# A change to a kernel

A Trainium2 kernel in Tile. Each change is traced through the code before it is run; then its result is given, and at the end why.

## The inputs

From the reference program:

~~~python
D_MODEL = 1024
BATCH = 1
SEQ = 1024
DEPTH = 2
GRID_W = 64
CTX_LEN = 256
HEAD_DIM = 64
D_CONV = 512
CONV_K = 31
NA_HEADS = 8
NA_MAX_ROWS = 8
NA_COLS = 16
WA_HEADS = 8
WA_KV_HEADS = 2
WA_WINDOW = 128
WA_BLOCK = 128
ROPE_BASE = 10000.0
EPS = 1e-6
D_NA = NA_HEADS * HEAD_DIM
D_WA = WA_HEADS * HEAD_DIM
D_WA_KV = WA_KV_HEADS * HEAD_DIM
SPLIT_SIZES = (2 * D_CONV, D_CONV, D_NA, D_NA, D_NA, D_NA, D_WA, D_WA_KV, D_WA_KV, D_WA, 3 * D_MODEL)
D_IN = sum(SPLIT_SIZES)
SPLIT_POINTS = tuple(int(v) for v in np.cumsum(SPLIT_SIZES)[:-1])
SPLIT_STARTS = (0,) + SPLIT_POINTS
kernel_name = 'hybrid_conv_natten_swa_prefix_dit_block'
_drawn_inputs = setup_inputs
def setup_inputs(seed: int = 0) -> dict:
    key = jax.random.key(seed)
    ks = jax.random.split(key, 24)
    L = DEPTH
    def nrm(k, shape, s):
        return jax.random.normal(k, shape, jnp.float32) * s
    return {
        'x': nrm(ks[0], (BATCH, SEQ, D_MODEL), 1.0),
        'c': nrm(ks[1], (BATCH, D_MODEL), 1.0),
        'ctx': nrm(ks[2], (BATCH, CTX_LEN, D_MODEL), 1.0),
        'c_ctx': nrm(ks[3], (D_MODEL,), 1.0),
        'norm_g': 1.0 + nrm(ks[4], (L, D_MODEL), 0.02),
        'w_ada': nrm(ks[5], (L, D_MODEL, 3 * D_MODEL), 0.5 * D_MODEL ** -0.5),
        'b_ada': nrm(ks[6], (L, 3 * D_MODEL), 0.02),
        'w_in': nrm(ks[7], (L, D_MODEL, D_IN), D_MODEL ** -0.5),
        'conv_w': nrm(ks[8], (L, CONV_K, D_CONV), CONV_K ** -0.5),
        'conv_b': nrm(ks[9], (L, D_CONV), 0.02),
        'cln_g': 1.0 + nrm(ks[10], (L, D_CONV), 0.02),
        'cln_b': nrm(ks[11], (L, D_CONV), 0.02),
        'w_proj_a': nrm(ks[12], (L, D_CONV, D_MODEL), D_CONV ** -0.5),
        'na_q_norm': 1.0 + nrm(ks[13], (L, HEAD_DIM), 0.02),
        'na_k_norm': 1.0 + nrm(ks[14], (L, HEAD_DIM), 0.02),
        'na_rpb': nrm(ks[15], (L, NA_HEADS, 2 * NA_MAX_ROWS - 1, 2 * NA_COLS - 1), 0.1),
        'w_proj_b': nrm(ks[16], (L, D_NA, D_MODEL), D_NA ** -0.5),
        'wa_q_norm': 1.0 + nrm(ks[17], (L, HEAD_DIM), 0.02),
        'wa_k_norm': 1.0 + nrm(ks[18], (L, HEAD_DIM), 0.02),
        'wa_sink': nrm(ks[19], (L, WA_HEADS), 1.0),
        'w_proj_c': nrm(ks[20], (L, D_WA, D_MODEL), D_WA ** -0.5),
        'w_o': nrm(ks[21], (L, D_MODEL, D_MODEL), D_MODEL ** -0.5),
    }
def setup_inputs(seed=0):
    import zlib
    import numpy as np
    out = dict(_drawn_inputs(seed))
    spreads = {}
    factors = {'ctx': 4.247,
     'norm_g': 8.0,
     'b_ada': 5.991,
     'conv_b': 8.0,
     'cln_g': 8.0,
     'cln_b': 8.0,
     'na_q_norm': 8.0,
     'na_k_norm': 8.0,
     'na_rpb': 8.0,
     'wa_q_norm': 8.0,
     'wa_k_norm': 8.0,
     'wa_sink': 8.0}
    for name, (base, spread) in spreads.items():
        noise = np.random.default_rng([zlib.crc32(name.encode()), seed]).standard_normal(out[name].shape)
        drawn = base * np.exp(spread * noise) if base else spread * noise
        out[name] = jnp.asarray(drawn.astype(out[name].dtype))
    for name, factor in factors.items():
        out[name] = (out[name] * factor).astype(out[name].dtype)
    return out
~~~

## The kernel

This version passes the check below. Parts that the changes do not touch are left out, as marked.

~~~python
from contextlib import ExitStack
import numpy as np
import concourse.bass as bass
import concourse.tile as tile
from concourse import mybir
from concourse._compat import with_exitstack
F32 = mybir.dt.float32
F32R = mybir.dt.float32r
I32 = mybir.dt.int32
AF = mybir.ActivationFunctionType
ALU = mybir.AluOpType
AX = mybir.AxisListType
PSUM = bass.MemoryType.PSUM
DRAM = bass.MemoryType.DRAM
L = 2
D = 1024
S = 1024
NC = 256
T = S + NC
EPS = 1e-6
# ... lines 21 to 27 stand in the diff
ORDER = ("u1", "u2", "u3", "u4", "g0", "u5", "g1", "g2", "g3")
WF = 4
RF = 2
# ... lines 31 to 37 stand in the diff
KC = 8
UW = 384
UC = 320
TAPS = 31
CPAD = 15
VP = 8
GROUPS = ((0, 512), (512, 512), (1024, 256))
@with_exitstack
def hybrid_block_kernel(
    ctx: ExitStack,
    tc: tile.TileContext,
    xT, cc, w_ada, b_ada, norm_g, wU, wG, wF, wP, wO,
    conv_w, conv_b, cln_g, cln_b,
    na_gain, wa_gain, na_bias, wa_sink, wa_mask, rope, ident_in,
    out,
    dbg=None,
    stop=None,
):
# ... lines 56 to 58 left out
    const = ctx.enter_context(tc.tile_pool(name="const", bufs=1))
    hpool = ctx.enter_context(tc.tile_pool(name="hpool", bufs=1))
    ps_mm = ctx.enter_context(tc.tile_pool(name="ps_mm", bufs=2, space=PSUM))
    ps_s = ctx.enter_context(tc.tile_pool(name="ps_s", bufs=1, space=PSUM))
    ps_t = ctx.enter_context(tc.tile_pool(name="ps_t", bufs=1, space=PSUM))
    ps_pv = ctx.enter_context(tc.tile_pool(name="ps_pv", bufs=1, space=PSUM))
    ps_tr = ctx.enter_context(tc.tile_pool(name="ps_tr", bufs=1, space=PSUM))
    dram = ctx.enter_context(tc.tile_pool(name="dram", bufs=1, space=DRAM))
    c_t = const.tile([128, KC, 2], F32, name="c_t")
    nc.sync.dma_start(out=c_t, in_=cc)
    ident = const.tile([128, 128], F32, name="ident")
    nc.sync.dma_start(out=ident, in_=ident_in)
    ones = const.tile([128, 128], F32, name="ones")
    nc.vector.memset(ones, 1.0)
    sc_t = const.tile([128, KC, 2], F32, name="sc_t")
    nc.scalar.activation(sc_t, c_t, AF.Tanh, scale=0.5)
    nc.vector.tensor_scalar(sc_t, sc_t, 0.5, 0.5, ALU.mult, ALU.add)
    nc.vector.tensor_tensor(sc_t, sc_t, c_t, ALU.mult)
    small = ctx.enter_context(tc.tile_pool(name="small", bufs=1))
    sp = ctx.enter_context(tc.tile_pool(name="sp", bufs=1))
    x1_d = dram.tile([KC, 128, T], F32, name="x1_d")
    glu_d = dram.tile([4, 128, T], F32, name="glu_d")
    cv_d = dram.tile([4, 128, T], F32, name="cv_d")
    mg_d = {br: dram.tile([KC, 128, T], F32, name=f"mg_{br}_d") for br in "abc"}
    act_d = {br: dram.tile([4, 128, T], F32, name=f"act_{br}_d") for br in "abc"}
    v_d = [[dram.tile([T, 256 if u < 4 else 128], F32, name=f"v_d{l}{u}") for u in range(6)] for l in range(L)]
    qk_d = [[dram.tile([T, 256 if u < 4 else UC], F32, name=f"qk_d{l}{u}") for u in range(6)] for l in range(L)]
    def dump(name, ap):
        if dbg is not None and name in dbg:
            nc.sync.dma_start(out=dbg[name], in_=ap)
    def rsqrt(pool, v, y, tag, bufs):
        shape = list(v.shape)
        a = pool.tile(shape, F32, tag=tag, bufs=bufs, name="rs_a")
        nc.vector.tensor_scalar(a.bitcast(I32), v.bitcast(I32), 1, None, ALU.logical_shift_right)
        nc.vector.tensor_scalar(y.bitcast(I32), a.bitcast(I32), -1, 0x5F3759DF - (1 << 31), ALU.mult, ALU.add)
        for _ in range(3):
            nc.vector.scalar_tensor_tensor(a, y, 0.5, v, ALU.mult, ALU.mult)
            nc.vector.tensor_tensor(a, a, y, ALU.mult)
            nc.vector.scalar_tensor_tensor(y, a, 1.5, y, ALU.subtract, ALU.mult)
    mods = []
    for l in range(L):
        m = const.tile([128, 24, 2], F32, name=f"mod{l}")
        mods.append(m)
    def load_layer_consts(l):
        t = {}
        def ld(nm, src, shape):
            t[nm] = const.tile(shape, F32, tag="lc_" + nm, bufs=2, name=f"lc_{nm}{l}")
            nc.sync.dma_start(out=t[nm], in_=src)
        ld("b_ada", b_ada[l], [128, 24])
        ld("norm_g", norm_g[l], [128, KC])
        yield t
        ld("conv_w", conv_w[l], [128, 4, TAPS])
        ld("conv_b", conv_b[l], [128, 4])
        ld("cln_g", cln_g[l], [128, 4])
        ld("cln_b", cln_b[l], [128, 4])
        ld("na_gain", na_gain[l], [128, 2])
        ld("sink", wa_sink[l], [128, 8])
        nc.vector.tensor_scalar(t["conv_b"], t["conv_b"], 2.0, None, ALU.mult)
        nc.vector.tensor_scalar(t["cln_g"], t["cln_g"], 0.25, None, ALU.mult)
        nc.vector.tensor_scalar(t["cln_b"], t["cln_b"], 0.5, None, ALU.mult)
        nc.vector.tensor_scalar(t["sink"], t["sink"], -1.0, None, ALU.mult)
        t["kg"] = const.tile([128, 1], F32, tag="lc_kg", bufs=2, name=f"kg{l}")
        nc.vector.scalar_tensor_tensor(
            t["kg"], t["na_gain"][:, 0:1], 0.125, t["na_gain"][:, 1:2], ALU.mult, ALU.mult
        )
    def ada_wide(l, lc, pool):
        src = w_ada[l].rearrange("(k p) n -> p k n", p=128)
        g = const.tile([128, KC, 2], F32, tag="gcol", name=f"gcol{l}")
        def turn(j0, row):
            pt = ps_tr.tile([128, 512], F32, tag="tr", name="ada_pt")
            for j in range(2):
                nc.tensor.transpose(pt[:, 2 * j:2 * j + 2], row[:, j * 128:(j + 1) * 128], ident[0:2, 0:2])
            nc.vector.tensor_tensor(
                mods[l][:, j0:j0 + 2, :], pt[:, 0:4].rearrange("p (j c) -> p j c", c=2),
                lc["b_ada"][:, j0:j0 + 2, None].to_broadcast([128, 2, 2]), ALU.add,
            )
            if j0 >= 8:
                gain_cols(l, lc, g, j0 - 8, 2)
        last = None
        for q in range(4):
            for j0 in (2 * q, 8 + 2 * q):
                ps = mm_tile("ada_ps")
                for k0 in range(0, KC, 4):
                    w = pool.tile([128, 4, 256], F32, tag="ada", bufs=6, name="w_ada_t")
                    nc.sync.dma_start(out=w, in_=src[:, k0:k0 + 4, j0 * 128:j0 * 128 + 256])
                    for k in range(4):
                        nc.tensor.matmul(
                            ps[0:2, 0:256], lhsT=sc_t[:, k0 + k, :], rhs=w[:, k, :],
                            start=(k0 + k == 0), stop=(k0 + k == KC - 1)
                        )
                row = pool.tile([2, 256], F32, tag="ada_r", bufs=2, name="ada_row")
                nc.vector.tensor_copy(row, ps[0:2, 0:256])
                if last is not None:
                    turn(*last)
# ... lines 153 to 190 stand in the diff
            lc["norm_g"][:, k0:k0 + nk, None].to_broadcast([128, nk, 2]), ALU.add, ALU.mult
        )
    def split_tiles(gi):
        n = GROUPS[gi][1]
        hh = hpool.tile([128, KC, n], F32R, tag=f"hh{gi}", name=f"hh{gi}")
        hl = hpool.tile([128, KC, n], F32R, tag=f"hl{gi}", name=f"hl{gi}")
        return hh, hl
    class Norm:
        def __init__(self, gi, pool):
            self.gi, self.pool, self.n = gi, pool, GROUPS[gi][1]
            self.acc = pool.tile([128, 544], F32, tag=("cva", "cvr")[gi % 2], bufs=(CVA, 1)[gi % 2], name="sqa")[:, 0:self.n]
        def add(self, x, k):
            if k == 0:
                nc.scalar.activation(self.acc, x, AF.Square)
                return
            sq = self.pool.tile([128, 512], F32, tag="t", bufs=3, name="sq")
            nc.scalar.activation(sq[:, 0:self.n], x, AF.Square)
            nc.vector.tensor_tensor(self.acc, self.acc, sq[:, 0:self.n], ALU.add)
        def steps(self, l, xt, g):
            n, gi, pool = self.n, self.gi, self.pool
            nb = n // 128
            ps = ps_tr.tile([128, 512], F32, tag="tr", name="ss_ps")
            for j in range(nb):
                nc.tensor.matmul(
                    ps[:, j:j + 1], lhsT=self.acc[:, j * 128:(j + 1) * 128], rhs=ones[:, 0:1], start=True, stop=True
                )
            v = small.tile([128, 4], F32, tag="nv", bufs=2, name="n_var")[:, 0:nb]
            r = small.tile([128, 4], F32, tag="nr", bufs=2, name="n_rstd")[:, 0:nb]
            nc.vector.tensor_scalar(v, ps[:, 0:nb], 1.0 / D, EPS, ALU.mult, ALU.add)
            rsqrt(small, v, r, "na", 2)
            dg = pool.tile([128, 512], F32, tag="t", bufs=3, name="diag")
            for j in range(nb):
                nc.gpsimd.tensor_scalar(dg[:, j * 128:(j + 1) * 128], ident, r[:, j:j + 1], 1.0, ALU.mult, ALU.mult)
            yield
            ps = ps_tr.tile([128, 512], F32, tag="tr", name="sr_ps")
            nc.tensor.matmul(ps[:, 0:n], lhsT=ones, rhs=dg[:, 0:n], start=True, stop=True)
            nc.scalar.activation(self.acc, ps[:, 0:n], AF.Copy)
# ... lines 228 to 231 left out
            for k in range(KC):
                nc.vector.tensor_tensor(xt[:, k, :], xt[:, k, :], self.acc, ALU.mult)
                nc.gpsimd.tensor_scalar(
                    xt[:, k, :], xt[:, k, :], g[:, k, ci:ci + 1], mods[l][:, k, ci:ci + 1], ALU.mult, ALU.add
# ... lines 236 to 239 left out
    def unit_weights(src, pa):
        n = src.shape[2]
        ws = []
        for k in range(KC):
            raw = pa.tile([128, UW], F32, tag="ru", bufs=RU, name="ru")
            nc.sync.dma_start(out=raw[:, 0:n], in_=src[:, k, :])
# ... lines 246 to 248 left out
            ws.append(w)
        return ws
    def wa_rope(v, t, pool, tab):
# ... lines 252 to 258 left out
        for e in range(2):
            cs, sn = tab[:, 8 if e else t, 0, :], tab[:, 8 if e else t, 1, :]
            nc.gpsimd.tensor_tensor(a1, vv[:, :, e], cs[:, None, None, :].to_broadcast(bc), ALU.mult)
            nc.gpsimd.tensor_tensor(a2, vv[:, :, e], sn[:, None, None, :].to_broadcast(bc), ALU.mult)
            nc.gpsimd.tensor_tensor(vv[:, :, e, 0], a1[:, :, 0], a2[:, :, 1], ALU.subtract)
            nc.gpsimd.tensor_tensor(vv[:, :, e, 1], a1[:, :, 1], a2[:, :, 0], ALU.add)
    def project_unit(l, u, h, pa, st, ws=None):
        na = u < 4
        nh = 4 if na else 5
        nqk = 64 * nh
        if ws is None:
# ... lines 270 to 275 left out
        late = []
        def send():
            while late:
                dst, src = late.pop(0)
                nc.sync.dma_start(out=dst, in_=src)
        for t in range(10):
# ... lines 282 to 285 left out
            c0 = 0 if full else (128 if na else 256)
# ... lines 287 to 313 left out
            nv = 2 if na else 1
            pv = ps[:, nqk:UW].rearrange("p (a d) -> p a d", d=64)
# ... lines 316 to 327 left out
        ps = ps_tr.tile([128, 512], F32, tag="tr", name="t_ps")
# ... lines 329 to 342 left out
    def build_head(l, st, u, pb, half, na, kload=None, qload=None, scale=None):
        rstd = st[u]
        nqt = 10 if l == 0 else 8
        src = qk_d[l][u].rearrange("(t p) c -> p t c", p=128)
        parts = []
        if kload:
# ... lines 349 to 359 left out
            def turn_k(gi):
# ... lines 361 to 363 left out
                ps, hi, lo = ordered(na, gi, ps[:, 0:n], kh, kl)
# ... lines 365 to 381 left out
        def turn_q(gi):
            o, n = GROUPS[gi]
            ps, hi, lo = ordered(na, gi, transposed(nmq, gi, na)[64 * half:64 * half + 64, 0:n], qt[0:64], qt[64:128])
# ... lines 385 to 388 left out
        for n, (norm, _, gi) in enumerate(parts):
# ... lines 390 to 436 left out
    def wa_tiles(l, head, st, lc, pb, hs, mask_t):
        kk, qt = hs["kk"], hs["qt"]
        src = v_d[l][4 + head // 4].rearrange("(t p) c -> p t c", p=128)
# ... lines 440 to 443 left out
        wv = st["wv"]
        dst = act_d["c"][head // 2][64 * (head % 2):64 * (head % 2) + 64]
        sink = lc["sink"][:, head:head + 1]
        for n2 in range(5 if l == 0 else 4):
            pair = [None, dst[:, n2 * 256:(n2 + 1) * 256].rearrange("p (g x) -> p g x", g=2), False]
            for i in range(2):
                n = 2 * n2 + i
                if n < 8:
                    b0, b1 = max(n - 1, 0), min(n + 2, 8)
                    w = (b1 - b0) * 128
                    for b in range(b0, b1):
                        if b not in wv:
                            wv[b] = pb.tile([128, 128], F32R, tag="vp", bufs=VP, name="wv")
# ... lines 457 to 467 left out
    class Tile:
# ... lines 469 to 473 left out
        def scores(self):
            w, pb, k0 = self.w, self.pb, self.b0 * 128
# ... lines 476 to 508 left out
        def turn(self):
# ... lines 510 to 513 left out
            self.pt = self.pb.tile([128, 5, 2, 128], F32R, tag="pt", bufs=2, name="pt")
# ... lines 515 to 517 left out
        def values(self):
            if self.idx == 0:
                self.pair[0] = new_pv()
            pv = self.pair[0][:, self.idx].rearrange("p b c -> p (b c)")
            for c in range(self.nch):
                nc.tensor.matmul(
                    pv, lhsT=self.vlist[c], rhs=self.pt[:, c].rearrange("p i q -> p (i q)"),
# ... lines 525 to 528 left out
    def combine(pv, dst, na, pb):
# ... lines 530 to 537 left out
        if na:
            o = o.rearrange("p g (i x) -> p i g x", i=2)
            b, e = [v.rearrange("p i (g x) -> p i g x", g=2) for v in (b, e)]
        nc.gpsimd.tensor_tensor(o, b, e, ALU.add)
        flush()
        unsent.append((dst, ob[0:64]))
    unsent = []
    def flush():
        while unsent:
            dst, src = unsent.pop()
            nc.sync.dma_start(out=dst, in_=src)
    def new_pv():
        t = ps_pv.tile([128, 512], F32, tag="pv", name="pv")
        return t.rearrange("p (a b c) -> p a b c", a=2, b=2)
    def load_w(src, pw, eng=nc.gpsimd):
        n = src.shape[1]
        raw = pw.tile([128, 4, 128], F32, tag="rf", bufs=RF, name="rf")
        nc.sync.dma_start(out=raw[:, 0:n, :], in_=src)
        w = pw.tile([128, 2, 4, 128], F32R, tag="wf", bufs=WF, name="wf")
# ... lines 557 to 559 left out
    def load_block(src, pw, eng=(nc.gpsimd, nc.gpsimd)):
        return chunks_of([load_w(src[:, 4 * i:4 * i + 4, :], pw, eng[i]) for i in range(2)])
    def run(gen):
        for _ in gen:
            pass
    class Fill:
        def __init__(self):
            self.items = []
            self.debt = 0.0
            self.done = set()
        def add(self, name, gen):
            self.items.append((name, gen))
        def pull(self, ns):
            self.debt += ns
            while self.debt > 0 and self.items:
                self.step()
            if not self.items:
                self.debt = 0.0
        def step(self):
            try:
                self.debt -= next(self.items[0][1])
            except StopIteration:
                self.done.add(self.items.pop(0)[0])
        def finish(self, name):
            while any(n == name for n, _ in self.items):
                self.step()
            self.debt = 0.0
# ... lines 587 to 598 left out
    def mm_tile(name):
        return ps_mm.tile([128, 512], F32, tag="mm", name=name)
    flip = [0]
    def s_tile(name):
        flip[0] ^= 1
        if flip[0]:
            return ps_s.tile([128, 1024], F32, tag="s", name=name)
        return ps_t.tile([128, 1024], F32, tag="t", name=name)
    def glu(l, c, h, pa, ngr):
        ws = unit_weights(wG[l, c], pa)
        yield SWITCH_NS
        for gi in range(ngr):
            o, n = GROUPS[gi]
            pg = mm_tile("glu_g")
            yield from product(lambda k, b: ws[k][:, b, 0:128], KC, h[gi], n, pg)
            yield 3 * max(n / 2.4, 107)
            pvv = mm_tile("glu_v")
            yield from product(lambda k, b: ws[k][:, b, 128:256], KC, h[gi], n, pvv)
            for i in range(0, n, 256):
                t = pa.tile([128, UC], F32, tag="stg", bufs=2, name="glu_t")[:, 0:256]
                nc.scalar.activation(t, pg[:, i:i + 256], AF.Tanh, scale=0.5)
# ... lines 620 to 639 stand in the diff
        odd = None
        for k in range(1, TAPS):
            tap = lc["conv_w"][:, c, k:k + 1]
# ... lines 643 to 698 stand in the diff
        yield from product(w, KC, h[gi], n, ps)
        nc.scalar.activation(t, ps[:, 0:n], AF.Tanh, scale=0.5)
        nc.vector.scalar_tensor_tensor(t, t, 1.0, ps[:, 0:n], ALU.add, ALU.mult)
        yield 3 * max(n / 2.4, 107)
    def gated(br, c, gi, t, ov, og):
        o, n = GROUPS[gi]
        a0, a1 = t, ov[:, 0:n]
        if br == "b" and gi < 2:
            a0 = a0.rearrange("p (r b c) -> p r b c", r=8, b=8)
            a1 = a1.rearrange("p (b r c) -> p r b c", b=8, r=8)
        nc.gpsimd.tensor_tensor(a0, a0, a1, ALU.mult)
        nc.scalar.activation(og[gi][0][:, c, :], t, AF.Copy)
        nc.gpsimd.tensor_tensor(og[gi][1][:, c, :], t, f32(og[gi][0][:, c, :]), ALU.subtract)
    def gated_tiles(po, ngr):
        og = []
        for gi in range(ngr):
            n = GROUPS[gi][1]
            og.append((
                po.tile([128, 4, n], F32R, tag=f"ogh{gi}", name=f"ogh{gi}"),
                po.tile([128, 4, n], F32R, tag=f"ogl{gi}", name=f"ogl{gi}"),
            ))
        return og
    I0 = {"a": 0, "b": 4, "c": 8}
    J0 = {"a": 12, "b": 20, "c": 28}
    class Pace:
        def __init__(self, gen, share):
            self.gen, self.share, self.credit = gen, share, 0.0
        def pull(self, ns):
            self.credit += ns * self.share
            while self.credit > 0:
                cost = next(self.gen, None)
                if cost is None:
                    self.credit = -1e12
                else:
                    self.credit -= cost
        def finish(self):
            run(self.gen)
    def along(gen, side):
# ... lines 737 to 749 stand in the diff
            for gi in range(ngr):
                o, n = GROUPS[gi]
                flip ^= 1
                ps = s_tile("mg_ps") if merges.wide and flip else mm_tile("mg_ps")
                yield from product(w, KC, h[gi], n, ps)
# ... lines 755 to 769 stand in the diff
            if c < 3:
                ws.append(load_block(wF[l, I0[br] + c + 1], pw))
            for gi in range(ngr):
                o, n = GROUPS[gi]
                ov = px.tile([128, 544], F32, tag="cv", bufs=1, name="ov")
                nc.sync.dma_start(out=ov[:, 0:n], in_=act_d[br][c][:, o:o + n])
# ... lines 776 to 782 stand in the diff
                wps.append(chunks_of([load_w(wP[l, pi, f + 2], pw)]))
            for gi in range(ngr):
# ... lines 785 to 791 stand in the diff
                    nc.vector.scalar_tensor_tensor(y[gi][:, f, :], t[:, 0:n], 1.0, pp[:, 0:n], ALU.add, ALU.mult)
                else:
                    nc.vector.scalar_tensor_tensor(t[:, 0:n], t[:, 0:n], 1.0, pp[:, 0:n], ALU.add, ALU.mult)
                    nc.gpsimd.tensor_tensor(y[gi][:, f, :], y[gi][:, f, :], t[:, 0:n], ALU.add)
    def output_pass(l, gi, y, ysp, pw, px, xsrc, norm=None, side=iter(()), ns=0):
        o, n = GROUPS[gi]
        ci = 1 if gi == 2 else 0
        for f in range(KC):
            w = load_block(wO[l, f], pw, (nc.gpsimd, nc.gpsimd if gi == 0 else nc.vector))
            xr = px.tile([128, 544], F32, tag="cv", bufs=1, name="xr")
            nc.sync.dma_start(out=xr[:, 0:n], in_=xsrc[f][:, o:o + n])
            ps = mm_tile("wo_ps")
            run(product(w, KC, ysp, n, ps))
            nc.vector.scalar_tensor_tensor(
                y[:, f, :], ps[:, 0:n], mods[l][:, 16 + f, ci:ci + 1], xr[:, 0:n], ALU.mult, ALU.add
            )
            dst = out if l == L - 1 else x1_d
            nc.sync.dma_start(out=dst[f][:, o:o + n], in_=y[:, f, :])
            if norm:
                norm.add(y[:, f, :], f)
            for _ in range(ns if f > 1 else 1):
                next(side, None)
    def sched():
        return tc.manual_schedule(engines={mybir.EngineType.PE})
    def attention(l, st, lc, pb, fill):
        need = {0: 0, 2: 1, 4: 2, 6: 3, 8: 4, 12: 5}
        info = [{} for _ in range(16)]
# ... lines 819 to 823 left out
        def build(i):
            if i in need:
                fill.finish(f"u{need[i]}")
            if i < 8:
                return na_build(l, i, st, lc, pb, info[i])
            return wa_build(l, i - 8, st, lc, pb, info[i])
        first = build(0)
        next(first)
        fill.pull(FIRST_NS)
        for _ in first:
            fill.pull(1500.0)
        last = []
        for i in range(16):
            nxt = None
            tiles = na_tiles(l, i, lc, pb, info[i], bias_t, mask_t) if i < 8 else wa_tiles(l, i - 8, st, lc, pb, info[i], mask_t)
            for n, tile_ in enumerate(tiles):
                tile_.scores()
                f = FILL_NS[l] * (0.6 if tile_.w == 0 else 1.0)
                fill.pull(f * 0.5)
                if len(last) > TL - 1:
                    last[-TL].turn()
# ... lines 845 to 847 left out
                if nxt is not None and (n == LOAD_AT or n > BUILD_AT[l][i % 2]):
                    next(nxt, None)
                fill.pull(f * 0.5)
# ... lines 851 to 853 left out
            if nxt is not None:
                run(nxt)
        for i in range(TL, 0, -1):
            last[-i].turn()
# ... lines 858 to 860 left out
    def advance(gen, tiles):
        for _ in range(KC * tiles):
            next(gen)
    ctx.enter_context(sched())
# ... lines 865 to 871 left out
    def side_pool(l, nm, left):
        return tc.tile_pool(name=f"{nm}{l}", bufs=1, reuse_waits="tile", side="left" if left == (l == 0) else "right")
    lcg = load_layer_consts(0)
    lc = next(lcg)
    spa = ExitStack()
    pa = spa.enter_context(side_pool(0, "pa", True))
    with side_pool(0, "st", False) as st:
        xs = {gi: st.tile([128, KC, GROUPS[gi][1]], F32, name=f"x{gi}") for gi in range(3)}
        def load_x(gi, parts):
            o, n = GROUPS[gi]
            for k in range(0, KC, KC // parts):
                e = k + KC // parts
                nc.sync.dma_start(out=xs[gi][:, k:e, :], in_=xT[k:e, :, o:o + n].rearrange("k p t -> p k t"))
        norms = {gi: Norm(gi, st) for gi in (0, 1)}
        for i, g in enumerate(ada_wide(0, lc, st)):
            if i == 0:
                load_x(0, 4)
            if i == 2:
                for k in range(KC):
                    norms[0].add(xs[0][:, k, :], k)
            if i == 3:
                step0 = norms[0].steps(0, xs[0], g)
            if i in (4, 5):
                next(step0)
# ... lines 896 to 899 left out
        run(lcg)
        run(step0)
        unit0 = project_unit(0, 0, h, pa, state, ws0)
        for gi in (1, 2):
            if gi == 2:
                norms[2] = Norm(2, st)
            for k in range(KC):
                norms[gi].add(xs[gi][:, k, :], k)
            step = norms[gi].steps(0, xs[gi], g)
            advance(unit0, 2)
            next(step)
            advance(unit0, 1)
            run(step)
        run(unit0)
    for l in range(L):
        ngr = 3 if l == 0 else 2
        pools = {}
        sw = ExitStack()
        fill = Fill()
        merges = Merges()
        def end_fill():
# ... lines 921 to 967 stand in the diff
        def split_y(gi):
            ysp[gi] = split_tiles(gi)
            for k in range(KC):
                nc.scalar.activation(ysp[gi][0][:, k, :], y[gi][:, k, :], AF.Copy, scale=0.25)
                nc.vector.scalar_tensor_tensor(
                    ysp[gi][1][:, k, :], y[gi][:, k, :], 0.25, f32(ysp[gi][0][:, k, :]), ALU.mult, ALU.subtract
                )
                yield
        run(split_y(0))
        xsrc = xT if l == 0 else x1_d
        if l + 1 == L:
            run(split_y(1))
            for gi in range(2):
                output_pass(l, gi, y[gi], ysp[gi], pw, px, xsrc)
            sw.close()
            return
        spa = ExitStack()
        pa = spa.enter_context(side_pool(l + 1, "pa", True))
        lc = lc_next
        g = const.tile([128, KC, 2], F32, tag="gcol", name=f"gcol{l + 1}")
        gain_cols(l + 1, lc, g, 0, KC)
        def splits():
            yield from split_y(1)
            yield from split_y(2)
        rest = splits()
        norms = {0: Norm(0, px), 1: Norm(1, px)}
        output_pass(l, 0, y[0], ysp[0], pw, px, xsrc, norms[0], rest, 2)
        run(rest)
        h = {}
        ws0 = unit_weights(wU[l + 1, 0], pa)
        step = norms[0].steps(l + 1, y[0], g)
        output_pass(l, 1, y[1], ysp[1], pw, px, xsrc, norms[1], step, 2)
        run(step)
        norms[2] = Norm(2, px)
        step = norms[1].steps(l + 1, y[1], g)
        output_pass(l, 2, y[2], ysp[2], pw, px, xsrc, norms[2], step, 2)
        run(step)
        unit0 = project_unit(l + 1, 0, h, pa, state, ws0)
        step = norms[2].steps(l + 1, y[2], g)
        advance(unit0, 1)
        next(step)
        advance(unit0, 1)
        run(step)
        run(unit0)
        sw.close()
_ORDER = [
    "xT", "cc", "w_ada", "b_ada", "norm_g", "wU", "wG", "wF", "wP", "wO", "conv_w", "conv_b", "cln_g", "cln_b",
    "na_gain", "wa_gain", "na_bias", "wa_sink", "wa_mask", "rope", "ident_in",
]
def _layout(inp):
    f = np.float32
    a = {k: np.asarray(v) for k, v in inp.items()}
    r = {}
    xt = np.concatenate([a["x"][0], a["ctx"][0]], axis=0).T
    r["xT"] = xt.reshape(KC, 128, T)
    r["cc"] = np.stack([a["c"][0].reshape(KC, 128).T, a["c_ctx"].reshape(KC, 128).T], axis=-1)
    r["w_ada"] = a["w_ada"]
    cols = lambda v, n: v.reshape(L, n, 128).transpose(0, 2, 1)
    r["b_ada"] = cols(a["b_ada"], 24)
    r["norm_g"] = cols(a["norm_g"], KC)
    w = a["w_in"]
    us = []
    for u in range(4):
        us.append(np.concatenate([w[:, :, b + u * 128:b + (u + 1) * 128] for b in (1536, 2048, 2560)], axis=-1))
    for g in range(2):
        us.append(np.concatenate([
            w[:, :, 3584 + g * 256:3584 + (g + 1) * 256], w[:, :, 4096 + g * 64:4096 + (g + 1) * 64],
            w[:, :, 4224 + g * 64:4224 + (g + 1) * 64]], axis=-1))
    r["wU"] = np.stack(us, axis=1).reshape(L, 6, KC, 128, UW).transpose(0, 1, 3, 2, 4)
    r["wG"] = np.stack([
        np.concatenate([w[:, :, 512 + c * 128:640 + c * 128], w[:, :, c * 128:128 + c * 128]], axis=-1)
        for c in range(4)], axis=1).reshape(L, 4, KC, 128, 256).transpose(0, 1, 3, 2, 4)
    starts = [1024, 3072, 4352] + [4864 + 512 * i for i in range(6)]
    blocks = np.concatenate([w[:, :, s:s + 512] for s in starts], axis=-1)
    r["wF"] = blocks.reshape(L, KC, 128, 36, 128).transpose(0, 3, 2, 1, 4)
    r["wP"] = np.stack([a["w_proj_a"], a["w_proj_b"], a["w_proj_c"]], axis=1).reshape(
        L, 3, 4, 128, KC, 128).transpose(0, 1, 4, 3, 2, 5)
    r["wO"] = a["w_o"].reshape(L, KC, 128, KC, 128).transpose(0, 3, 2, 1, 4)
    r["conv_w"] = a["conv_w"].reshape(L, TAPS, 4, 128).transpose(0, 3, 2, 1)
    for n in ("conv_b", "cln_g", "cln_b"):
        r[n] = cols(a[n], 4)
    r["na_gain"] = np.stack([np.concatenate([a[n]] * 2, axis=-1) for n in ("na_q_norm", "na_k_norm")], axis=-1)
    r["wa_gain"] = np.broadcast_to(
        np.stack([a["wa_q_norm"]] * 4 + [a["wa_k_norm"]], axis=1)[:, None], (L, 128, 5, 64))
# ... lines 1052 to 1076 left out
def kernel(**inputs):
# ... lines 1078 to 1081 left out
    args = [
        nc.dram_tensor("in_" + n, arrays[n].shape, mybir.dt.from_np(arrays[n].dtype), kind="ExternalInput").ap()
        for n in _ORDER
    ]
    args.append(nc.dram_tensor("out_y", (KC, 128, S), F32, kind="ExternalOutput").ap())
# ... lines 1087 to 1091 left out
~~~

## The check

Each version is built for the chip and then run in the instruction-level simulator with its race detector on. The run must end, and the outputs must be finite and agree with the reference within bounds. A version can fail by a data race, a semaphore race, a deadlock, NaN or inf, wrong values, a read of memory that it has not written, or a refusal by the build. The simulator fills memory that was never written with NaN and refuses most reads of bytes that still belong to an earlier tile. Tile gives a tile its slot at its first write; tiles of one tag take their slots in the order in which the code first writes them, while other ready work may be reordered; a deadlock over slots is found when the kernel is built.

## Change 1, to the kernel above

~~~diff
--- before.py
+++ after.py
@@ -21,7 +21,7 @@
 NEG = -3.0e38
 FILL_NS = (1975.0, 2300.0)
 FIRST_NS = 8000.0
-SHARE = (1.0, 0.7)
+SHARE = (0.9, 0.6)
 LOAD_AT = 0
 SWITCH_NS = 0.0
 BUILD_AT = ((0, 1), (0, 1))
@@ -31,7 +31,6 @@
 WU = 8
 RU = 5
 CVA = 2
-EARLY = 3
 END_NS = 4000.0
 TL = 2
 SOLO = 4
@@ -153,38 +152,46 @@
                 last = (j0, row)
                 yield g
         turn(*last)
-    def ada_block(l, lc, j0, px):
-        src = w_ada[l].rearrange("(k p) n -> p k n", p=128)
-        ncol = 1 if l == L - 1 and j0 >= 16 else 2
-        acc = px.tile([128, 544], F32, tag="cva", bufs=CVA, name="ada_acc")
-        av = acc[:, 0:512].rearrange("p (c n) -> p c n", c=2)
-        for k0 in range(0, KC, 2):
-            if k0 % 4:
-                w = px.tile([128, 544], F32, tag="ln_s", name="w_ada_s")
-            else:
-                w = px.tile([128, 544], F32, tag="cvr", name="w_ada_s")
-            wv = w[:, 0:512].rearrange("p (k n) -> p k n", k=2)
-            nc.sync.dma_start(out=wv, in_=src[:, k0:k0 + 2, j0 * 128:j0 * 128 + 256])
-            for k in range(k0, k0 + 2):
-                for c in range(ncol):
-                    s = sc_t[:, k, c:c + 1]
-                    if k == 0:
-                        nc.vector.tensor_scalar(av[:, c], wv[:, 0], s, None, ALU.mult)
-                    else:
-                        nc.vector.scalar_tensor_tensor(av[:, c], wv[:, k - k0], s, av[:, c], ALU.mult, ALU.add)
-            yield 2 * ncol * 490.0
-        yield 0.0
-        pt = ps_tr.tile([128, 512], F32, tag="tr", name="ada_sum")
-        for j in range(2):
-            for c in range(ncol):
-                nc.tensor.matmul(
-                    pt[:, 2 * j + c:2 * j + c + 1], lhsT=av[:, c, j * 128:(j + 1) * 128], rhs=ones[:, 0:1],
-                    start=True, stop=True
+    def ada_blocks(items, pool):
+        late = []
+        def sums():
+            while late:
+                l, lc, j0, ncol, av = late.pop(0)
+                pt = ps_tr.tile([128, 512], F32, tag="tr", name="ada_sum")
+                for j in range(2):
+                    for c in range(ncol):
+                        nc.tensor.matmul(
+                            pt[:, 2 * j + c:2 * j + c + 1], lhsT=av[:, c, j * 128:(j + 1) * 128], rhs=ones[:, 0:1],
+                            start=True, stop=True
+                        )
+                nc.vector.tensor_tensor(
+                    mods[l][:, j0:j0 + 2, 0:ncol], pt[:, 0:4].rearrange("p (j c) -> p j c", c=2)[:, :, 0:ncol],
+                    lc["b_ada"][:, j0:j0 + 2, None].to_broadcast([128, 2, ncol]), ALU.add,
                 )
-        nc.vector.tensor_tensor(
-            mods[l][:, j0:j0 + 2, 0:ncol], pt[:, 0:4].rearrange("p (j c) -> p j c", c=2)[:, :, 0:ncol],
-            lc["b_ada"][:, j0:j0 + 2, None].to_broadcast([128, 2, ncol]), ALU.add,
-        )
+        for l, lc, j0 in items:
+            src = w_ada[l].rearrange("(k p) n -> p k n", p=128)
+            ncol = 1 if l == L - 1 and j0 >= 16 else 2
+            acc = pool.tile([128, 512], F32, tag="ada", bufs=2, name="ada_acc")
+            av = acc.rearrange("p (c n) -> p c n", c=2)
+            for k0 in range(0, KC, 2):
+                w = pool.tile([128, 512], F32, tag="w_ada", bufs=2, name="w_ada_s")
+                wv = w.rearrange("p (k n) -> p k n", k=2)
+                nc.sync.dma_start(out=wv, in_=src[:, k0:k0 + 2, j0 * 128:j0 * 128 + 256])
+                for k in range(k0, k0 + 2):
+                    for c in range(ncol):
+                        s = sc_t[:, k, c:c + 1]
+                        if k == 0:
+                            nc.vector.tensor_scalar(av[:, c], wv[:, 0], s, None, ALU.mult)
+                        else:
+                            nc.vector.scalar_tensor_tensor(
+                                av[:, c], wv[:, k - k0], s, av[:, c], ALU.mult, ALU.add
+                            )
+                yield 2 * ncol * 490.0
+                if k0 == 4:
+                    sums()
+            late.append((l, lc, j0, ncol, av))
+        yield 6000.0
+        sums()
     def gain_cols(l, lc, g, k0, nk):
         nc.vector.scalar_tensor_tensor(
             g[:, k0:k0 + nk], mods[l][:, 8 + k0:8 + k0 + nk, :], 1.0,
@@ -620,20 +627,15 @@
                 nc.vector.scalar_tensor_tensor(t, t, 1.0, pvv[:, i:i + 256], ALU.add, ALU.mult)
                 nc.sync.dma_start(out=glu_d[c][:, o + i:o + i + 256], in_=t)
             yield 3 * max(n / 2.4, 107)
-    def conv(l, gi, c, lc, px, turn):
-        o, n = GROUPS[gi]
-        lo, hi = (0, S) if gi < 2 else (S, T)
-        a = px.tile([128, 544], F32, tag="cva", bufs=CVA, name="cv_in")
-        s0, s1 = max(o - CPAD, lo), min(o + n + CPAD, hi)
-        d0 = s0 - (o - CPAD)
-        if d0:
-            nc.vector.memset(a[:, 0:d0], 0.0)
-        if d0 + s1 - s0 < n + 2 * CPAD:
-            nc.vector.memset(a[:, d0 + s1 - s0:n + 2 * CPAD], 0.0)
-        nc.sync.dma_start(out=a[:, d0:d0 + s1 - s0], in_=glu_d[c][:, s0:s1])
+    def conv(l, lo, hi, c, lc, pc):
+        n = hi - lo
+        cost = n / 0.96 + 220
+        a = pc.tile([128, S + 2 * CPAD], F32, tag="cva", bufs=CVA, name="cv_in")
+        nc.vector.memset(a[:, 0:CPAD], 0.0)
+        nc.vector.memset(a[:, CPAD + n:2 * CPAD + n], 0.0)
+        nc.sync.dma_start(out=a[:, CPAD:CPAD + n], in_=glu_d[c][:, lo:hi])
         yield 0.0
-        tags = ("cvr", "ln_s") if turn else ("ln_s", "cvr")
-        r = px.tile([128, 544], F32, tag=tags[0], bufs=1, name="cv_out")[:, 0:n]
+        r = pc.tile([128, S], F32, tag="cvr", bufs=2, name="cv_out")[:, 0:n]
         nc.vector.tensor_scalar(
             r, a[:, 0:n], lc["conv_w"][:, c, 0:1], lc["conv_b"][:, c:c + 1], ALU.mult, ALU.add
         )
@@ -643,56 +645,72 @@
             if k < SOLO or k % 2 != SOLO % 2:
                 nc.vector.scalar_tensor_tensor(r, a[:, k:k + n], tap, r, ALU.mult, ALU.add)
             elif odd is None:
-                odd = px.tile([128, 544], F32, tag=tags[1], bufs=1, name="cv_odd")[:, 0:n]
+                odd = pc.tile([128, S], F32, tag="cvo", bufs=1, name="cv_odd")[:, 0:n]
                 nc.vector.tensor_scalar(odd, a[:, k:k + n], tap, None, ALU.mult)
             else:
                 nc.vector.scalar_tensor_tensor(odd, a[:, k:k + n], tap, odd, ALU.mult, ALU.add)
-            if k == TAPS - 1 and odd is not None:
-                nc.vector.tensor_tensor(r, r, odd, ALU.add)
-            yield n / 0.96 + 220
-        nc.sync.dma_start(out=cv_d[c][:, o:o + n], in_=r)
-    def conv_norm(l, gi, lc, pw, px):
+            yield cost
+        nc.vector.tensor_tensor(r, r, odd, ALU.add)
+        nc.sync.dma_start(out=cv_d[c][:, lo:hi], in_=r)
+        yield 2 * cost
+    def conv_norm(l, gi, lc, pc):
         o, n = GROUPS[gi]
+        nb = n // 128
+        step = n / 0.96 + 160
         xs = []
         for c in range(4):
-            pool, tg, nb, sz = ((pw, "t", 3, 512), (px, "cva", CVA, 544), (px, "cva", CVA, 544), (px, "cvr", 1, 544))[c]
-            a = pool.tile([128, sz], F32, tag=tg, bufs=nb, name="ln_in")
+            a = pc.tile([128, 512], F32, tag=f"ln_x{gi}{c}", bufs=1, name="ln_in")
             nc.sync.dma_start(out=a[:, 0:n], in_=cv_d[c][:, o:o + n])
             xs.append(a[:, 0:n])
-        step = n / 0.96 + 160
+        acc = pc.tile([128, 512], F32, tag=f"ln_s{gi}", bufs=1, name="ln_s")[:, 0:n]
         yield 0.0
-        acc = px.tile([128, 544], F32, tag="ln_s", bufs=1, name="ln_s")[:, 0:n]
         nc.vector.tensor_tensor(acc, xs[0], xs[1], ALU.add)
         for c in (2, 3):
             nc.vector.tensor_tensor(acc, acc, xs[c], ALU.add)
         yield 3 * step
         ps = ps_tr.tile([128, 512], F32, tag="tr", name="ln_ps")
         nc.tensor.matmul(ps[:, 0:n], lhsT=ones, rhs=acc, start=True, stop=True)
-        acc = px.tile([128, 544], F32, tag="ln_s", bufs=1, name="ln_q")[:, 0:n]
         for c in range(4):
             nc.vector.scalar_tensor_tensor(xs[c], ps[:, 0:n], -1.0 / 512, xs[c], ALU.mult, ALU.add)
             sq = acc if c == 0 else ps_pv.tile([128, 512], F32, tag="pv", name="ln_sq")[:, 0:n]
             nc.scalar.activation(sq, xs[c], AF.Square)
             if c > 0:
                 nc.vector.tensor_tensor(acc, acc, sq, ALU.add)
-            yield 2 * step
-        v = ps_pv.tile([128, 512], F32, tag="pv", name="ln_ps2")[:, 0:n]
-        nc.tensor.matmul(v, lhsT=ones, rhs=acc, start=True, stop=True)
-        nc.vector.tensor_scalar(v, v, 0.25 / 512, EPS, ALU.mult, ALU.add)
-        rsqrt(ps_tr, v, acc, "tr", 1)
-        yield 12 * step
+        yield 7 * step
+        ps = ps_tr.tile([128, 512], F32, tag="tr", name="ln_ps2")
+        for j in range(nb):
+            nc.tensor.matmul(
+                ps[:, j:j + 1], lhsT=acc[:, j * 128:(j + 1) * 128], rhs=ones[:, 0:1], start=True, stop=True
+            )
+        v = small.tile([128, 4], F32, tag="nv", bufs=2, name="n_var")[:, 0:nb]
+        r = small.tile([128, 4], F32, tag="nr", bufs=2, name="n_rstd")[:, 0:nb]
+        nc.vector.tensor_scalar(v, ps[:, 0:nb], 0.25 / 512, EPS, ALU.mult, ALU.add)
+        rsqrt(small, v, r, "na", 2)
+        for j in range(nb):
+            nc.gpsimd.tensor_scalar(acc[:, j * 128:(j + 1) * 128], ident, r[:, j:j + 1], 1.0, ALU.mult, ALU.mult)
+        yield 2500.0
+        ps = ps_tr.tile([128, 512], F32, tag="tr", name="ln_pr")[:, 0:n]
+        nc.tensor.matmul(ps, lhsT=ones, rhs=acc, start=True, stop=True)
         for c in range(4):
-            nc.vector.tensor_tensor(xs[c], xs[c], acc, ALU.mult)
+            nc.vector.tensor_tensor(xs[c], xs[c], ps, ALU.mult)
             nc.scalar.activation(
                 xs[c], xs[c], AF.Identity, scale=lc["cln_g"][:, c:c + 1], bias=lc["cln_b"][:, c:c + 1]
             )
-            yield step
-        t = px.tile([128, 544], F32, tag="ln_s", bufs=1, name="ln_t")[:, 0:n]
+        yield 4 * step
         for c in range(4):
-            nc.scalar.activation(t, xs[c], AF.Tanh)
-            nc.vector.scalar_tensor_tensor(xs[c], t, 1.0, xs[c], ALU.add, ALU.mult)
+            nc.scalar.activation(acc, xs[c], AF.Tanh)
+            nc.vector.scalar_tensor_tensor(xs[c], acc, 1.0, xs[c], ALU.add, ALU.mult)
             nc.sync.dma_start(out=act_d["a"][c][:, o:o + n], in_=xs[c])
-            yield step
+        yield 4 * step
+    def in_turns(gens):
+        gens = list(gens)
+        while gens:
+            for g in list(gens):
+                cost = next(g, None)
+                if cost is None:
+                    gens.remove(g)
+                else:
+                    yield cost
     def gate(w, h, gi, t):
         n = GROUPS[gi][1]
         ps = mm_tile("gt_ps")
@@ -737,13 +755,6 @@
         for ns in gen:
             side.pull(ns)
     def merge_gates(l, h, pw, ngr, merges):
-        def load():
-            if merges.todo:
-                br, f = merges.todo.pop(0)
-                merges.ready.append((br, f, load_block(wF[l, J0[br] + f], pw)))
-        while len(merges.ready) < 2:
-            load()
-        yield END_NS
         flip = 0
         while merges.ready:
             br, f, w = merges.ready.pop(0)
@@ -755,15 +766,17 @@
                 t = pw.tile([128, 512], F32, tag="t", bufs=3, name="mg_t")
                 nc.scalar.activation(t[:, 0:n], ps[:, 0:n], AF.Tanh, scale=0.5)
                 nc.scalar.dma_start(out=mg_d[br][f][:, o:o + n], in_=t[:, 0:n])
-                merges.done += gi == ngr - 1
                 yield 3 * max(n / 2.4, 107)
-            load()
+            merges.load(l, pw)
     class Merges:
         def __init__(self):
             self.todo = [(br, f) for br in "bca" for f in range(KC)]
-            self.ready, self.wide, self.done = [], False, 0
-    def branch(l, br, h, pw, px, og, y, first, ngr, side):
-        pi = "abc".index(br)
+            self.ready, self.wide = [], False
+        def load(self, l, pw):
+            if self.todo:
+                br, f = self.todo.pop(0)
+                self.ready.append((br, f, load_block(wF[l, J0[br] + f], pw)))
+    def gate_blocks(l, br, h, pw, px, og, ngr, side):
         ws = [load_block(wF[l, I0[br]], pw)]
         for c in range(4):
             w = ws.pop(0)
@@ -776,7 +789,10 @@
                 t = pw.tile([128, 512], F32, tag="t", bufs=3, name="gt_t")[:, 0:n]
                 along(gate(w, h, gi, t), side)
                 gated(br, c, gi, t, ov, og)
+    def project(l, br, pw, og, y, first, ngr, side):
+        pi = "abc".index(br)
         wps = [chunks_of([load_w(wP[l, pi, f], pw)]) for f in range(2)]
+        flip = 0
         for f in range(KC):
             wp = wps.pop(0)
             if f + 2 < KC:
@@ -785,7 +801,8 @@
                 o, n = GROUPS[gi]
                 t = pw.tile([128, 512], F32, tag="t", bufs=3, name="mg_in")
                 nc.sync.dma_start(out=t[:, 0:n], in_=mg_d[br][f][:, o:o + n])
-                pp = s_tile("pp_ps")
+                flip ^= 1
+                pp = s_tile("pp_ps") if flip else mm_tile("pp_ps")
                 along(product(wp, 4, og[gi], n, pp), side)
                 side.pull(3 * max(n / 2.4, 107))
                 if first:
@@ -921,47 +938,50 @@
             spa.close()
             pools["pw"] = sw.enter_context(side_pool(l, "pw", True))
             pools["mg"] = merge_gates(l, h, pools["pw"], ngr, merges)
-            while merges.done < EARLY:
-                yield next(pools["mg"])
+            merges.load(l, pools["pw"])
+            merges.load(l, pools["pw"])
+            yield END_NS
         for nm in ORDER:
             i = int(nm[1])
             fill.add(nm, project_unit(l, i, h, pa, state) if nm[0] == "u" else glu(l, i, h, pa, ngr))
         fill.add("end", end_fill())
+        fill.add("mg", (ns for _ in range(1) for ns in pools["mg"]))
         def side_norm():
-            for i in range(4 * ngr):
-                yield from conv(l, i % ngr, i // ngr, lc, px, i % 2)
-            for gi in range(ngr):
-                yield from conv_norm(l, gi, lc, pw, px)
-        def side_ada():
-            yield from norming
-            for j in range(16, 24, 2):
-                yield from ada_block(l, lc, j, px)
-            if l + 1 < L:
-                for j in range(0, 16, 2):
-                    yield from ada_block(l + 1, lc_next, j, px)
+            for c in range(4):
+                yield from conv(l, 0, S, c, lc, pools["pc"])
+                if ngr == 3:
+                    yield from conv(l, S, T, c, lc, pools["pc"])
+            yield from in_turns(conv_norm(l, gi, lc, pools["pc"]) for gi in range(ngr))
         with side_pool(l, "pb", False) as pb:
             wa_tables(l, pb)
             attention(l, state, lc, pb, fill)
             fill.finish("end")
         pw = pools["pw"]
         merges.wide = True
-        px = sw.enter_context(side_pool(l, "px", True))
-        norming = side_norm()
-        if l + 1 < L:
-            lcg = load_layer_consts(l + 1)
-            lc_next = next(lcg)
-            run(lcg)
-        side = Pace(side_ada(), SHARE[0])
-        along(pools["mg"], side)
-        side.share = SHARE[1]
         spo = ExitStack()
         po = spo.enter_context(side_pool(l, "po", False))
+        with side_pool(l, "pc", True) as pools["pc"]:
+            norming = Pace(side_norm(), SHARE[0])
+            along(pools["mg"], norming)
+            if l + 1 < L:
+                lcg = load_layer_consts(l + 1)
+                lc_next = next(lcg)
+                run(lcg)
+            og = gated_tiles(po, ngr)
+            gate_blocks(l, "b", h, pw, pools["pc"], og, ngr, norming)
+            norming.finish()
+        px = sw.enter_context(side_pool(l, "px", True))
         py = sw.enter_context(side_pool(l, "py", True))
         y = {gi: py.tile([128, KC, GROUPS[gi][1]], F32, name=f"y{gi}") for gi in range(ngr)}
+        cols = [(l, lc, j) for j in range(16, 24, 2)]
+        if l + 1 < L:
+            cols += [(l + 1, lc_next, j) for j in range(0, 16, 2)]
+        side = Pace(ada_blocks(cols, px), SHARE[1])
         for br in "bca":
-            if br == "a":
-                run(norming)
-            branch(l, br, h, pw, px, gated_tiles(po, ngr), y, br == "b", ngr, side)
+            if br != "b":
+                og = gated_tiles(po, ngr)
+                gate_blocks(l, br, h, pw, px, og, ngr, side)
+            project(l, br, pw, og, y, br == "b", ngr, side)
         side.finish()
         spo.close()
         ysp = {}
~~~

### Trace

1. The diff, hunk by hunk.
   - SHARE becomes (0.9, 0.6), and EARLY goes.
   - `ada_block` becomes `ada_blocks`: tags `ada` and `w_ada`, [128,512], two slots each, with late sums in `ps_tr`.
   - `conv` runs over the whole range, with tags `cva` (1054 wide), `cvr` and `cvo` in a new pool `pc`.
   - `conv_norm` gets tags `ln_x{gi}{c}` and `ln_s{gi}`, a narrow rstd through `small`, and a diagonal matmul. `in_turns` interleaves the groups.
   - `merge_gates` loses its preload and its `done` count. `Merges.load` is new.
   - `branch` splits into `gate_blocks` and `project`. `pp` alternates between `s_tile` and `mm_tile`.
   - The driver adds a fill item "mg", scopes `pc`, and opens `px` and `py` after it.

2. Does a late ada sum lose its slot? Block 0 writes `ada` slot 0. Block 1 writes slot 1 and calls `sums()` at k0=4, which reads slot 0. Block 2 then takes slot 0. A middle block repeats this, and the last is served after `yield 6000.0`. For l=1, ncol=1, so the matmuls write pt columns 0 and 2, and `[:, :, 0:ncol]` reads exactly those. Each product is a single start=True matmul, so clearing bits in the bank harms no open group. `side.finish()` precedes `output_pass` and `gain_cols`. This closes.

3. Conv edges. For n=1024, zeros fill 0:15 and 1039:1054, and the DMA fills 15:1039. Tap 0 reads 0:1024, tap 15 reads 15:1039 and tap 30 reads 30:1054. For n=256, zeros fill 0:15 and 271:286, and tap 30 reads 30:286. Every byte read is written. With SOLO=4, taps 1 to 3 and the odd ones go to `r`. Tap 4 creates `odd`, and later even taps add to it. The final add joins both. Values hold.

4. Interleaved conv_norm: does any group hold `tr` or `pv` across a yield? `ln_ps` is last read in the c=3 subtraction, before `yield 7 * step`. `ln_ps2` is read by `tensor_scalar(v, ps...)` before the next yield, and `ln_pr` before `yield 4 * step`. `ln_sq` ends within its loop trip. `nv`, `nr` and `na` also end before the yield, so three groups can share two slots. `acc` persists under its own tag per group.

5. Rstd arithmetic. `ps[:, j]` puts the sum for token 128j+m on partition m. GpSimd writes ident times r[:, j] into SBUF, with no PSUM operand. The ones matmul gives r[q,j] on every partition at column 128j+q. Scale 0.25/512 and EPS are as before. VectorE takes one PSUM input in `tensor_tensor(xs[c], xs[c], ps)`, within the rule of one tensor input from PSUM in the Trainium skill's page "PSUM — Partial Sum Buffer". Legal and correct.

6. The "mg" item. The generator expression evaluates only `range(1)` early, so `pools["mg"]` is looked up after "end" has set it. Two `merges.load` calls take 4 `wf` slots, which is WF. Each later load follows the last matmul of the popped block. A plain `for` does not close the inner generator, so `along(pools["mg"], norming)` resumes it. During attention `wide` is False, so only `mm` slots are taken. `finish("end")` stops at "end". This closes.

7. Gates and projection. `gate_blocks` for "b" gets `pools["pc"]` and uses tag `cv` there. `norming.finish()` precedes the close of `pc`, and it also precedes the reads of `act_d["a"]`. `og` for "b" comes from `po`, opened before `pc` on the other side. `pp` in `mm_tile` is [128,512] with n at most 512. The side work uses only `tr`. PSUM stays at 2+2+2+1+1 = 8 banks. No slot cycle appears.

8. Space while `pc` is open, layer 0, bytes per partition.
   - `pc` = cva 2×4216 = 8432, cvr 8192, cvo 4096, ln_x 12×2048 = 24576, ln_s 6144, cv 2176: 53616.
   - `hpool` = 2×8×1280×4 = 81920.
   - `pw` = rf 4096 + wf 4×4096 = 16384 + t 6144: 26624.
   - `po` = 2×4×1280×4 = 40960.
   - The sum is 203120, which leaves 9872 for the constants. It fits.

9. Space while `px`, `py` and `po` are open, layer 0. `py` = 8×1280×4 = 40960. `px` must cover every tag made in it:
   - ada 2×2048 = 4096
   - w_ada 4096
   - cv 2176
   - Norm's cva 2×2176 = 4352
   - Norm's cvr 2176
   - Norm's t 3×2048 = 6144

   Sum: 23040. Then 81920 + 26624 + 40960 + 40960 + 23040 = 213504. The Trainium skill's page "SBUF — State Buffer" gives 224 KiB less 16 KiB of descriptor scratch, about 208 KiB, or 212992. The five pools alone exceed that by 512.

10. The constants come on top. c_t 64, ident 512, ones 512, sc_t 64, gcol 64, mods 384. The doubled layer constants are 2×(96+32+496+16+16+16+8+32+4) = 1432. That is 3032 before padding, `small` and `sp`. The new total is at least 216536.

11. Does the same count refuse the passing kernel? There `px` held cv 2176, cva 4352, cvr 2176, ln_s 2176 and t 6144: 17024. The pools give 207488, and with 3032 the total is 210520. That fits, with 2472 left for `small`, `sp` and padding. The change gives 2176 back with `ln_s` and adds 8192, a net 6016, more than that remainder.

12. Could Norm's tags escape the peak? `px` is opened below `py` on the same side, and Norm's tiles are made in it after `spo.close()`. If the pool reserves all its tags as one region, the peak includes them while `po` is live. If tags were placed one by one at their call, the peak with `po` would be 213504 less 12672, and would fit. The printed lines do not state which. Under the whole-pool count the old version fits narrowly, and its ada blocks shared the conv tags.

13. Weighing. Values, slot order, PSUM lifetimes and operand rules close. The remaining fault is the space of `px`+`py`+`po`+`pw`+`hpool` in layer 0, met at build before any run. The forecast is a refusal for space, with doubt over how pool regions are sized.

Verdict before the run: the build refuses it (chance of passing: 42 in 100).

### Result

The version was refused by the build.

~~~text
ValueError: Not enough space for pool "py0" with 40 kb per partition, max_allocated=0 in MemoryType.SB. There was 34.4375 kb per partition left
  Pool allocated at kernel.py:974
  line 1108, in kernel: hybrid_block_kernel(tc, *args)
~~~

## Trying a fix

Steps 9 to 13 found this fault. `py0` asks 40 KiB and 34.4375 are left, so 5696 bytes are missing. Tags `ada` and `w_ada` in `px` hold 8192; placing their tiles in Norm's `cva` and `t`, idle until `side.finish()`, frees them.

~~~diff
--- before.py
+++ after.py
@@ -172,8 +172,8 @@
             src = w_ada[l].rearrange("(k p) n -> p k n", p=128)
             ncol = 1 if l == L - 1 and j0 >= 16 else 2
-            acc = pool.tile([128, 512], F32, tag="ada", bufs=2, name="ada_acc")
-            av = acc.rearrange("p (c n) -> p c n", c=2)
+            acc = pool.tile([128, 544], F32, tag="cva", bufs=CVA, name="ada_acc")
+            av = acc[:, 0:512].rearrange("p (c n) -> p c n", c=2)
             for k0 in range(0, KC, 2):
-                w = pool.tile([128, 512], F32, tag="w_ada", bufs=2, name="w_ada_s")
+                w = pool.tile([128, 512], F32, tag="t", bufs=3, name="w_ada_s")
                 wv = w.rearrange("p (k n) -> p k n", k=2)
                 nc.sync.dma_start(out=wv, in_=src[:, k0:k0 + 2, j0 * 128:j0 * 128 + 256])
~~~

`px` falls from 23040 to 14848 bytes, so `py0` fits with 2496 to spare; that is also below the passing version's 17024. Shapes and counts match Norm's tags. CVA is 2, so late sums keep their two slots, and every ada tile is finished before Norm writes. The doubt left is a slot or order fault in the restructured side work that the refusal hid; it weighs little against the closed trace. Chance of passing: 86 in 100.

The patched version passed the check.

The run confirms that the patched version builds and passes the check; it was not run on a chip. The patch cures the fault. The late sums, the cost yields and two accumulator slots stay, and staging now has three slots. It gives up separate tags: `Norm`'s first writes to `cva` and `t` wait for the last ada use of those slots. The two edits were not tested apart.

## Why change 1 failed

The rule that a pool is placed whole comes from the message. `Norm`'s tiles are made in `px` after `spo.close()`, yet their tags count from the opening of `px`, while `po` is still open. Before the change the ada and conv tiles shared `Norm`'s `cva` and `cvr` and added only `ln_s`, so the count fitted, by 320 bytes.

On a chip. The build refuses this version, so no program exists and nothing reaches a chip.

The trace in hindsight. The forecast was right. Step 9 decided it, adding `Norm`'s `cva`, `cvr` and `t` to the ada tags in `px`. Step 11's comparison with the passing kernel pointed the same way. With a limit of about 212,800 bytes, the message implies about 5,000 bytes outside the five pools, which is about 2,000 beyond step 10's 3032: `small`, `sp`, padding and whatever the left-out lines place; the printed text does not split it further. The result settles step 12's doubt about pool sizing: `px` counts all its tags at once. Two side remarks are too broad, and neither touches the verdict. Step 2's "For l=1, ncol=1" holds only for `j0 >= 16`: the items `(l + 1, lc_next, j)` have `j` below 16, so their `ncol` is 2. Step 7's "The side work uses only `tr`" holds for `ada_blocks`, but `conv_norm`, part of the side work of `gate_blocks` for "b", also takes `ps_pv` for `ln_sq`, as step 4 says. The patched version passed, so the run bears out the steps on values, slots and PSUM lifetimes as far as the check reaches.

To carry over. When a change adds tags to a pool, for instance in place of tags shared with a later user of it, add up every tag the pool will ever hold, at the moment when the pools open together with it take the most bytes.
